# Rescheduling of constant loads, front-end splits, attention steps, mixer norm sums and held-row splits across the engines

A Trainium2 kernel in raw Bass, reviewed for correctness before it was run.

## The reference

~~~python
import jax, jax.numpy as jnp
from jax import lax
import numpy as np
D_MODEL = 1024
BATCH = 1
SEQ = 256
DEPTH = 1
D_MIX = D_MODEL
D_CONV = D_MIX // 2
D_ATTN = D_MIX - D_CONV
CONV_WIDTH = 3
ATTN_HEADS = 8
HEAD_DIM = D_ATTN // ATTN_HEADS
MOBA_BLOCK = 256
MOBA_TOPK = 3
Q_CHUNK = 128
D_PROJ = 3 * D_CONV + 3 * D_ATTN
PEER_HEADS = 8
PEER_NKEYS = 128
PEER_N = PEER_NKEYS * PEER_NKEYS
PEER_DKEY = 256
PEER_TOPK = 16
PEER_CHUNK = 128
EPS = 1e-6
NEG = -1e30
kernel_name = "hymba_conv_moba_peer_block"
def rmsnorm(x, g):
    xf = x.astype(jnp.float32)
    y = xf * lax.rsqrt(jnp.mean(xf * xf, axis=-1, keepdims=True) + EPS)
    return (y * g.astype(jnp.float32)).astype(x.dtype)
def short_conv_mixer(b_gate, c_gate, h, conv_w):
    u = c_gate * h
    y = lax.conv_general_dilated(
        u, conv_w[:, None, :].astype(u.dtype), window_strides=(1,),
        padding=[(CONV_WIDTH - 1, 0)], dimension_numbers=("NWC", "WIO", "NWC"),
        feature_group_count=D_CONV)
    return b_gate * y
def moba_attention(q, k, v):
    b_, s_, h_, hd = q.shape
    nb = -(-s_ // MOBA_BLOCK)
    pad = nb * MOBA_BLOCK - s_
    kp = jnp.pad(k, ((0, 0), (0, pad), (0, 0), (0, 0)))
    vp = jnp.pad(v, ((0, 0), (0, pad), (0, 0), (0, 0)))
    kb = kp.reshape(b_, nb, MOBA_BLOCK, h_, hd).transpose(0, 3, 1, 2, 4)
    vb = vp.reshape(b_, nb, MOBA_BLOCK, h_, hd).transpose(0, 3, 1, 2, 4)
    k_mean = jnp.mean(kb.astype(jnp.float32), axis=3)
    qh = q.transpose(0, 2, 1, 3)
    gate = jnp.einsum("bhsd,bhnd->bhsn", qh.astype(jnp.float32), k_mean)
    own = jnp.arange(s_, dtype=jnp.int32) // MOBA_BLOCK
    past = jnp.arange(nb, dtype=jnp.int32)[None, :] < own[:, None]
    gate = jnp.where(past[None, None], gate, NEG)
    k_sel = min(MOBA_TOPK, nb)
    _, sel = lax.top_k(gate, k_sel)
    valid = sel < own[None, None, :, None]
    nc = s_ // Q_CHUNK
    q_c = qh.reshape(b_, h_, nc, Q_CHUNK, hd).transpose(0, 2, 1, 3, 4).reshape(b_ * nc, h_, Q_CHUNK, hd)
    sel_c = sel.reshape(b_, h_, nc, Q_CHUNK, k_sel).transpose(0, 2, 1, 3, 4).reshape(b_ * nc, h_, Q_CHUNK, k_sel)
    val_c = valid.reshape(b_, h_, nc, Q_CHUNK, k_sel).transpose(0, 2, 1, 3, 4).reshape(b_ * nc, h_, Q_CHUNK, k_sel)
    b_idx = jnp.repeat(jnp.arange(b_, dtype=jnp.int32), nc)
    c_idx = jnp.tile(jnp.arange(nc, dtype=jnp.int32), b_)
    scale = 1.0 / math_sqrt(hd)
    def step(args):
        qc, selc, validc, bi, ci = args
        kbb = kb[bi]
        vbb = vb[bi]
        k_g = jax.vmap(lambda kh, sh: kh[sh])(kbb, selc)
        v_g = jax.vmap(lambda vh, sh: vh[sh])(vbb, selc)
        q_pos = ci * Q_CHUNK + jnp.arange(Q_CHUNK, dtype=jnp.int32)
        own_b = (ci * Q_CHUNK) // MOBA_BLOCK
        k_own = lax.dynamic_index_in_dim(kbb, own_b, axis=1, keepdims=False)
        v_own = lax.dynamic_index_in_dim(vbb, own_b, axis=1, keepdims=False)
        s_sel = jnp.einsum("hqd,hqkjd->hqkj", qc, k_g).astype(jnp.float32) * scale
        s_sel = jnp.where(validc[..., None], s_sel, NEG).reshape(h_, Q_CHUNK, k_sel * MOBA_BLOCK)
        s_own = jnp.einsum("hqd,hjd->hqj", qc, k_own).astype(jnp.float32) * scale
        k_pos = own_b * MOBA_BLOCK + jnp.arange(MOBA_BLOCK, dtype=jnp.int32)
        s_own = jnp.where(k_pos[None, None, :] <= q_pos[None, :, None], s_own, NEG)
        p = jax.nn.softmax(jnp.concatenate([s_sel, s_own], axis=-1), axis=-1)
        p_sel = p[..., : k_sel * MOBA_BLOCK].reshape(h_, Q_CHUNK, k_sel, MOBA_BLOCK).astype(v.dtype)
        p_own = p[..., k_sel * MOBA_BLOCK:].astype(v.dtype)
        return (jnp.einsum("hqkj,hqkjd->hqd", p_sel, v_g)
                + jnp.einsum("hqj,hjd->hqd", p_own, v_own))
    o = lax.map(step, (q_c, sel_c, val_c, b_idx, c_idx))
    o = o.reshape(b_, nc, h_, Q_CHUNK, hd).transpose(0, 1, 3, 2, 4)
    return o.reshape(b_, s_, h_ * hd)
def math_sqrt(n):
    return float(np.sqrt(n))
def peer_ffn(x, w_query, sub_keys1, sub_keys2, expert_down, expert_up):
    b_, s_, d_ = x.shape
    t = b_ * s_
    half = PEER_DKEY // 2
    def step(xc):
        qry = (xc @ w_query).reshape(PEER_CHUNK, PEER_HEADS, PEER_DKEY)
        s1 = jnp.einsum("chd,hnd->chn", qry[..., :half], sub_keys1).astype(jnp.float32)
        s2 = jnp.einsum("chd,hnd->chn", qry[..., half:], sub_keys2).astype(jnp.float32)
        v1, i1 = lax.top_k(s1, PEER_TOPK)
        v2, i2 = lax.top_k(s2, PEER_TOPK)
        cand = (v1[..., :, None] + v2[..., None, :]).reshape(PEER_CHUNK, PEER_HEADS, PEER_TOPK * PEER_TOPK)
        cidx = (i1[..., :, None] * PEER_NKEYS + i2[..., None, :]).reshape(PEER_CHUNK, PEER_HEADS, PEER_TOPK * PEER_TOPK)
        top_s, pos = lax.top_k(cand, PEER_TOPK)
        eidx = jnp.take_along_axis(cidx, pos, axis=-1)
        g = jax.nn.softmax(top_s, axis=-1).astype(xc.dtype)
        u = expert_down[eidx]
        act = jax.nn.gelu(jnp.einsum("chkd,cd->chk", u, xc), approximate=False)
        vv = expert_up[eidx]
        return jnp.einsum("chk,chkd->cd", g * act, vv)
    out = lax.map(step, x.reshape(t // PEER_CHUNK, PEER_CHUNK, d_))
    return out.reshape(b_, s_, d_)
def setup_inputs(seed: int = 0) -> dict:
    key = jax.random.key(seed)
    ks = jax.random.split(key, 16)
    f32 = jnp.float32
    nrm = lambda k, shape, sc: jax.random.normal(k, shape, f32) * sc
    gain = lambda k, n: 1.0 + 0.02 * jax.random.normal(k, (DEPTH, n), f32)
    return {
        "x": jax.random.normal(ks[0], (BATCH, SEQ, D_MODEL), f32),
        "norm_mix_g": gain(ks[1], D_MODEL),
        "w_in": nrm(ks[2], (DEPTH, D_MODEL, D_PROJ), D_MODEL ** -0.5),
        "conv_w": nrm(ks[3], (DEPTH, CONV_WIDTH, D_CONV), CONV_WIDTH ** -0.5),
        "norm_conv_out_g": gain(ks[4], D_CONV),
        "norm_attn_out_g": gain(ks[5], D_ATTN),
        "w_out": nrm(ks[6], (DEPTH, D_MIX, D_MODEL), D_MIX ** -0.5),
        "norm_ffn_g": gain(ks[7], D_MODEL),
        "peer_w_query": nrm(ks[8], (DEPTH, D_MODEL, PEER_HEADS * PEER_DKEY), D_MODEL ** -0.5),
        "peer_sub_keys1": nrm(ks[9], (DEPTH, PEER_HEADS, PEER_NKEYS, PEER_DKEY // 2), (PEER_DKEY // 2) ** -0.5),
        "peer_sub_keys2": nrm(ks[10], (DEPTH, PEER_HEADS, PEER_NKEYS, PEER_DKEY // 2), (PEER_DKEY // 2) ** -0.5),
        "peer_down": nrm(ks[11], (DEPTH, PEER_N, D_MODEL), D_MODEL ** -0.5),
        "peer_up": nrm(ks[12], (DEPTH, PEER_N, D_MODEL), 0.5),
        "final_norm_g": 1.0 + 0.02 * jax.random.normal(ks[13], (D_MODEL,), f32),
    }
def reference(x, norm_mix_g, w_in, conv_w, norm_conv_out_g, norm_attn_out_g, w_out,
              norm_ffn_g, peer_w_query, peer_sub_keys1, peer_sub_keys2, peer_down,
              peer_up, final_norm_g):
    b_, s_, _ = x.shape
    for l in range(DEPTH):
        h = rmsnorm(x, norm_mix_g[l])
        proj = h @ w_in[l]
        b_gate, c_gate, h_c, q, k, v = jnp.split(
            proj, [D_CONV, 2 * D_CONV, 3 * D_CONV, 3 * D_CONV + D_ATTN, 3 * D_CONV + 2 * D_ATTN], axis=-1)
        y_conv = short_conv_mixer(b_gate, c_gate, h_c, conv_w[l])
        y_attn = moba_attention(q.reshape(b_, s_, ATTN_HEADS, HEAD_DIM),
                                k.reshape(b_, s_, ATTN_HEADS, HEAD_DIM),
                                v.reshape(b_, s_, ATTN_HEADS, HEAD_DIM))
        mixed = jnp.concatenate([rmsnorm(y_conv, norm_conv_out_g[l]),
                                 rmsnorm(y_attn, norm_attn_out_g[l])], axis=-1)
        x = x + mixed @ w_out[l]
        x = x + peer_ffn(rmsnorm(x, norm_ffn_g[l]), peer_w_query[l], peer_sub_keys1[l],
                         peer_sub_keys2[l], peer_down[l], peer_up[l])
    return rmsnorm(x, final_norm_g)
_drawn_inputs = setup_inputs
def setup_inputs(seed=0):
    import zlib
    import numpy as np
    out = dict(_drawn_inputs(seed))
    spreads = {}
    factors = {}
    for name, (base, spread) in spreads.items():
        noise = np.random.default_rng([zlib.crc32(name.encode()), seed]).standard_normal(out[name].shape)
        drawn = base * np.exp(spread * noise) if base else spread * noise
        out[name] = __import__('jax').numpy.asarray(drawn.astype(out[name].dtype))
    for name, factor in factors.items():
        out[name] = (out[name] * factor).astype(out[name].dtype)
    return out
~~~

## The kernel before

This version passed the check below.

Parts that the change does not touch are left out, as marked.

~~~python
import concourse.bass as bass
from concourse import mybir
from contextlib import ExitStack
P = 128
T = 256
TT = T // P
D = 1024
KC = D // P
HEADS, HD = 8, 64
NKEYS = 128
PH, TOPK = 8, 16
EPS = 1e-6
NEG = -1e30
LOWEST = -3.4e38
QK0, V0, CONV0, WOUT0, WQ0, DOWN0 = 0, 8, 12, 24, 32, 48
EARLY = 32
HELD = 8
AHEAD = EARLY + HELD
HELD0 = DOWN0 + EARLY
PAIR0 = DOWN0 + AHEAD
PAIRS = NKEYS - AHEAD
UP0 = PAIR0 + 2 * PAIRS
BLOCKS = UP0 + AHEAD
RING = 4
POOL0 = WQ0 + RING
MIXED_LO = UP0 + RING
QUAD = 4
GROUPS = T // QUAD
SPAN = GROUPS // HELD
BY_POOL = QUAD - 1
PIECES = SPAN // 2
LOOK = 2
(ACT_V, ACT_ROOT_MIXER, ACT_EXP, ACT_PICKED) = range(1, 5)
(X_MIXED, X_MIXED_B, PICKED_SCORES) = range(1, 4)
NORM_X, NORM_X_MIXED, NORM_FINAL = range(3)
SPLIT_X, SPLIT_MIXER, SPLIT_X_MIXED = 0, 4, 12
PE_NORMS, PE_PICKED = range(1, 3)
DVE_PICKED = 62
# ... lines 39 to 42 left out
POOL_SPLITS = [sum(split_by_pool(m) for m in range(n + 1)) for n in range(BLOCKS)]
def pool_splits(n):
    return POOL_SPLITS[n]
def raw_use(n):
    if n < HELD0:
        return n // RING + 1
# ... lines 49 to 53 left out
def block_kernel(nc, x, stream, keys, columns, consts, final_g, x_mixed_dram, out):
    f32, f32r, u32, bf16 = mybir.dt.float32, mybir.dt.float32r, mybir.dt.uint32, mybir.dt.bfloat16
    ALU, ACT, AX = mybir.AluOpType, mybir.ActivationFunctionType, mybir.AxisListType
    ctx = ExitStack()
    with ctx:
        def sb(name, shape, dt=f32):
            return ctx.enter_context(nc.sbuf_tensor(name, shape, dt))
        def sem(name):
            return ctx.enter_context(nc.semaphore(name))
# ... lines 63 to 79 left out
        stats = sb("stats", [P, 60])
        def view(at, *shape):
            n = 1
            for s in shape:
# ... lines 84 to 111 left out
        x_scaled = view(26624, TT, D)
        square_x = view(24576, TT, D)
        x_mixed = view(28672, TT, D)
        x_sb = view(30720, TT, D)
        lookup = view(30720, PH * TOPK, TOPK)
        mixer_sq = view(18432, KC, T)
        top1 = small[:, 0:512].rearrange("p (t h k) -> p t h k", t=TT, k=TOPK)
        top1_at = small[:, 512:1024].bitcast(u32).rearrange("p (t h k) -> p t h k", t=TT, k=TOPK)
        pos = small[:, 1024:1152].bitcast(u32)
        picked = small[:, 1152:1920].rearrange("p (c t k) -> p c t k", c=3, t=TT)
        final_gain = view(0, D)
        result = view(D, TT, D)
        final_sq = [view(3 * D, D), view(4 * D, D)]
        x_again = view(20 * T, TT, D)
        hot_w = raw[:, 2:4, :].rearrange("p a (b u n) -> p (a b) u n", b=2, u=QUAD)
        hot_j = [w.rearrange("p a (u n) -> p (a u) n", n=NKEYS) for w in (w_hi[:, :, :], w_lo[:, :, :])]
        hot_j += [hi[:, 2, b * QUAD * NKEYS:(b + 1) * QUAD * NKEYS].rearrange("p (u n) -> p u n", n=NKEYS)
                  for b in range(2)]
        root, rstd, eps = stats[:, 2:4], stats[:, 4:6], stats[:, 48:49]
# ... lines 131 to 136 left out
        scales = stats[:, 6:6 + 2 * SPAN].rearrange("p (a g) -> p a g", g=SPAN)
        g_mix, g_out, g_ffn = cols[:, 0:8], cols[:, 8:16], cols[:, 16:24]
        conv_w = cols[:, 24:36].rearrange("p (c w) -> p c w", w=3)
        acc = ctx.enter_context(nc.psum_tensor("acc", [P, 4, 512], f32))
        front = ctx.enter_context(nc.psum_tensor("front", [P, 4, 512], f32))
        work, proj = [front[:, b, :] for b in range(2)], [front[:, 2 + b, :] for b in range(2)]
        def acc_view(k):
            return acc[:, k // 2, (k % 2) * T:(k % 2 + 1) * T]
        def held_view(r, b):
            return acc[:, :, :].rearrange("p a n -> p (a n)")[:, bass.ds(r * T + b * HELD // 2 * T, T)]
        def mixer_hi(c):
            return w_hi[:, c, :] if c < 2 else act_hi[:, c, :]
        def mixer_lo(c):
            return w_lo[:, c, :] if c < 2 else act_lo[:, c, :]
        routed = [bank[:, :] for bank in work + proj]
        x_spilled = sem("x_spilled")
        x_reloaded = sem("x_reloaded")
        turned = sem("turned")
        x_loaded = [sem(f"x_loaded{t}") for t in range(TT)]
        consts_loaded = sem("consts_loaded")
        keys_loaded = sem("keys_loaded")
        gain_loaded = sem("gain_loaded")
        out_stored = sem("out_stored")
        raw_loaded = [sem(f"raw_loaded{s}") for s in range(RING)]
        hi_ready = sem("hi_ready")
        lo_by_pool = sem("lo_by_pool")
        lo_by_dve = sem("lo_by_dve")
# ... lines 164 to 173 left out
        probs_ready = sem("probs_ready")
        turned_ready = sem("turned_ready")
        turned_taken = sem("turned_taken")
        head_ready = sem("head_ready")
        heads_taken = sem("heads_taken")
        c_taken = sem("c_taken")
        conv_squared = sem("conv_squared")
        eps_ready = sem("eps_ready")
        squares_summed = sem("squares_summed")
        root_ready = sem("root_ready")
        scaled_ready = sem("scaled_ready")
        tile_projected = sem("tile_projected")
        act_high = sem("act_high")
        act_split = sem("act_split")
        total_ready = sem("total_ready")
        result_ready = sem("result_ready")
        key_scores = sem("key_scores")
# ... lines 191 to 201 left out
        block = ctx.enter_context(nc.Block())
        def wait_low(eng, n):
            if split_by_pool(n):
                eng.wait_ge(lo_by_pool, pool_splits(n))
            else:
                eng.wait_ge(lo_by_dve, dve_splits(n))
        def piece(q):
            return slice(q * D // PIECES, (q + 1) * D // PIECES)
        @block.sync
        def _(sp):
            def load(n, s):
                sp.dma_start(raw[:, s, :], stream[bass.ds(n, 1), :, :].rearrange("a p n -> (a p) n")
                             ).then_inc(raw_loaded[s], 16)
            def refill(first, last, waits):
                with sp.Fori(0, (last - first) // RING) as r:
                    for s in range(RING):
                        semaphore, start, step = waits(s)
                        sp.wait_ge(semaphore, r * step + start)
                        load(r * RING + (first + s), s)
            def taking_turns(first):
                def waits(s):
                    n = first - RING + s
                    if s % 2 == 0:
                        return lo_by_pool, pool_splits(n), 2
                    return lo_by_dve, dve_splits(n), 2
                return waits
            for t in range(TT):
                sp.dma_start(x_sb[:, t, :], x[t * P:(t + 1) * P, :]).then_inc(x_loaded[t], 16)
            for s in range(RING):
                load(s, s)
            sp.dma_start(keys_sb, keys.rearrange("p (h n) -> p h n", n=NKEYS)).then_inc(keys_loaded, 16)
            refill(RING, CONV0 + RING, taking_turns(RING))
            refill(CONV0 + RING, WOUT0 + RING, lambda s: (lo_by_pool, pool_splits(CONV0 + s), RING))
            refill(WOUT0 + RING, POOL0 + RING, taking_turns(WOUT0 + RING))
            refill(POOL0 + RING, HELD0, lambda s: (lo_by_pool, pool_splits(POOL0 + s), RING))
            for s in range(2):
                wait_low(sp, HELD0 - RING + s)
                load(HELD0 + s, s)
            for n in range(HELD0 + 2, PAIR0 + 2):
                wait_low(sp, n - 2)
                load(n, n % 2)
            sp.wait_ge(router_ready, GROUPS)
            for s in (2, 3):
                load(PAIR0 + s, s)
            refill(PAIR0 + RING, MIXED_LO + RING, taking_turns(PAIR0 + RING))
            rest = BLOCKS - 2 * RING
            def by_dve(first):
                return lambda s: (lo_by_dve, dve_splits(first - RING + s), RING)
            refill(MIXED_LO + RING, rest, by_dve(MIXED_LO + RING))
            sp.wait_ge(w_lo_ready, 28)
            sp.dma_start(final_gain, final_g.partition_broadcast(P)).then_inc(gain_loaded, 16)
# ... lines 253 to 259 left out
        def _(pool):
            def split(n, s):
                pool.wait_ge(hi_ready, n + 1)
                pool.tensor_tensor(lo[:, s, :], raw[:, s, :], hi[:, s, :].bitcast(f32),
                                   ALU.subtract).then_inc(lo_by_pool, 1)
# ... lines 265 to 268 left out
            def every(first, last):
                with pool.Fori(0, (last - first) // RING) as r:
                    for s in range(RING):
                        split(r * RING + (first + s), s)
            every_other(QK0, CONV0)
            every(CONV0, WOUT0)
            every_other(WOUT0, POOL0)
            every(POOL0, HELD0)
            split(HELD0, 0)
            pool.wait_ge(act_step, ACT_PICKED)
            with pool.Fori(0, HELD // RING) as r:
                for b in range(RING):
                    for g in range(SPAN):
                        at = RING * SPAN * r + (b * SPAN + g)
                        pool.wait_ge(hot_ready, at + 1)
                        weight = picked_T[:, 1, bass.ds(at * QUAD, BY_POOL)]
                        pool.tensor_tensor(hot_w[:, g % RING, 0:BY_POOL, :],
                                           hot_i[:, g % RING, :, 0:BY_POOL].rearrange("p n u -> p u n"),
                                           weight.unsqueeze(2).to_broadcast([P, BY_POOL, NKEYS]),
                                           ALU.mult).then_inc(hot_weighted, 1)
                        if g >= PIECES:
                            if g == PIECES:
                                pool.wait_ge(hi_ready, r * RING + (HELD0 + b + 2))
                            s, part = (b + 1) % 2, piece(g - PIECES)
                            done = pool.tensor_tensor(lo[:, s, part], raw[:, s, part], hi[:, s, part].bitcast(f32),
                                                      ALU.subtract)
                            if g == SPAN - 1:
                                done.then_inc(lo_by_pool, 1)
            split(PAIR0 + 2, 2)
            every_other(PAIR0 + RING, MIXED_LO)
        @block.scalar
        def _(act):
            def high(n, s, loaded=None):
                act.wait_ge(raw_loaded[s], 16 * raw_use(n) if loaded is None else loaded)
                act.activation(hi[:, s, :], raw[:, s, :], ACT.Copy).then_inc(hi_ready, 1)
            def highs(first, r, s):
                high(None, s, r * 16 + 16 * raw_use(first + s))
            def norm(which, source, scratch, waits):
                for t in range(TT):
# ... lines 308 to 313 left out
            def transposed_high(gains, first):
                for k in range(KC):
                    act.wait_ge(turned, first + k // 2 + 1)
                    done = act.activation(act_hi[:, k, :], acc_view(k), ACT.Copy, scale=gains[:, k:k + 1])
                    if k % 2:
                        done.then_inc(act_high, 1)
            act.preload_act_table(ACT.Sqrt)
            act.dma_start(cols[:, :], columns).then_inc(consts_loaded, 16)
            act.dma_start(ident[:, :], consts[:, 0:128]).then_inc(consts_loaded, 16)
            act.dma_start(iota[:, :], consts[:, 128:256]).then_inc(consts_loaded, 16)
            act.dma_start(consts_front, consts[:, 256:768]).then_inc(consts_loaded, 16)
            act.wait_ge(eps_ready, 1)
            norm(NORM_X, lambda t: x_sb[:, t, :], lambda t: square_x[:, t, :], [(x_loaded[t], 16) for t in range(TT)])
            high(0, 0)
            high(1, 1)
            high(2, 2)
            high(3, 3)
            act.wait_ge(consts_loaded, 64)
            transposed_high(g_mix, 0)
            with act.Fori(0, (V0 - QK0) // RING) as r:
                for s in range(RING):
                    act.wait_ge(block_used, r * RING + (s + 1))
                    act.activation(qk_T[:, bass.ds(r * RING + s, 1), :], proj[s % 2][:, 0:T].unsqueeze(1),
                                   ACT.Copy).then_inc(proj_taken, 1)
                    highs(RING, r, s)
            for n in range(V0, CONV0):
                act.wait_ge(block_used, n + 1)
                if n == CONV0 - 1:
                    act.activation(v_sb, acc[:, 0:2, :], ACT.Copy).then_inc(act_step, 1)
                high(n + RING, n % RING)
            def mixer_high(c):
                if c < 4:
                    act.wait_ge(conv_taken, 2 * c + 2)
                act.activation(mixer_hi(c), mixer_T[:, c, :], ACT.Copy, scale=g_out[:, c:c + 1]).then_inc(act_high, 1)
            for st in range(WOUT0 - CONV0):
                n, c = CONV0 + st, st // 3
                act.wait_ge(block_used, n + 1)
                if st % 3 == 0:
                    if c >= 2:
                        act.wait_ge(conv_taken, 2 * (c - 2) + 1)
                    act.activation(c_gate[:, c % 2, :], proj[n % 2][:, 0:T], ACT.Copy).then_inc(proj_taken, 1)
                if st < HEADS:
                    b = st % 2
                    act.wait_ge(masked_ready, st + 1)
                    if st >= 2:
                        act.wait_ge(turned_ready, st - 1)
                    act.activation(probs[:, b, 0:P], masked[:, b, 0:P], ACT.Exp,
                                   bias=neg_max[:, b, 0:1], accum_out=prob_sum[:, b, 0:1])
                    act.activation(probs[:, b, P:384], masked[:, b, P:384], ACT.Exp,
                                   bias=neg_max[:, b, 1:2], accum_out=prob_sum[:, b, 1:2]
                                   ).then_inc(exp_ready, 1)
                high(n + RING, n % RING)
                if 2 <= st < HEADS + 2:
                    h = st - 2
                    act.wait_ge(turned_ready, h + 1)
                    if h >= 2:
                        act.wait_ge(head_ready, h - 1)
                    act.activation(probs_T[:, h % 2, :], acc[:, 2 + h % 2, 0:384], ACT.Copy
                                   ).then_inc(turned_taken, 1)
                if 3 <= st < HEADS + 3 and st % 2 == 0:
                    h = st - 3
                    act.wait_ge(head_ready, h + 1)
                    act.activation(mixer_T[:, 4 + h // 2, :], acc[:, (h // 2) % 2, 0:T], ACT.Copy)
                    act.activation(mixer_sq[:, 4 + h // 2, :], acc[:, (h // 2) % 2, 0:T], ACT.Square
                                   ).then_inc(heads_taken, 1)
                if st == HEADS:
                    act.preload_act_table(ACT.Sqrt)
                if st >= WOUT0 - CONV0 - 2:
                    mixer_high(st - (WOUT0 - CONV0 - 2))
            for c in range(2, KC):
                mixer_high(c)
            for c in range(4):
                act.activation(mixer_sq[:, c, :], mixer_T[:, c, :], ACT.Square).then_inc(conv_squared, 1)
            for k in range(KC - 1):
                act.wait_ge(block_used, WOUT0 + k + 1)
                high(WOUT0 + RING + k, k % RING)
                if k == 1:
                    act.wait_ge(pe_step, PE_NORMS)
                    act.activation(root_mixer, work[0][:, 0:2 * TT], ACT.Sqrt, bias=eps,
                                   scale=1.0 / 512).then_inc(act_step, 1)
            norm(NORM_X_MIXED, lambda t: x_mixed[:, t, :], lambda t: square_x[:, t, :],
                 [(dve_ready, X_MIXED + t) for t in range(TT)])
            act.dma_start(x_mixed_dram.rearrange("(t p) n -> p t n", p=P), x_mixed).then_inc(x_spilled, 16)
            transposed_high(g_ffn, KC // 2)
            act.wait_ge(block_used, WQ0)
            high(WQ0 + RING - 1, RING - 1)
            def key_scores_out(q):
                for t in range(TT):
                    act.wait_ge(key_scores, TT * q + t + 1)
                    act.activation(scores[:, t, 4 * q:4 * q + 4, :],
                                   work[t][:, :].rearrange("p (h n) -> p h n", n=NKEYS),
                                   ACT.Copy).then_inc(key_scores_taken, 1)
            for k in range(DOWN0 - WQ0):
                act.wait_ge(block_used, WQ0 + k + 1)
                act.activation(query_T[:, k, :], proj[k % 2][:, 0:T], ACT.Copy).then_inc(proj_taken, 1)
                high(WQ0 + k + RING, k % RING)
                if k >= 6 and k % 4 == 2:
                    key_scores_out((k - 6) // 4)
# ... lines 412 to 419 left out
            for s in range(RING):
# ... lines 421 to 428 left out
                if s == RING - 2:
                    act.wait_ge(pe_step, PE_PICKED)
                    act.activation(picked_i[:, :], work[0][:, 0:T], ACT.Copy)
                    act.activation(picked_T[:, 0, :], work[0][:, T:2 * T], ACT.Copy)
                    act.activation(picked_T[:, 1, :], work[1][:, 0:T], ACT.Copy).then_inc(act_step, 1)
            act.wait_ge(x_spilled, 16)
            def weight(g, s, scale):
                act.wait_ge(hot_ready, g + 1)
                act.activation(hot_w[:, s, BY_POOL, :], hot_i[:, s, :, BY_POOL], ACT.Copy,
                               scale=scale).then_inc(hot_weighted_act, 1)
            def held_row(r, b, last=False):
                count = SPAN - LOOK if last else SPAN
                ahead = picked_T[:, 1, bass.ds(r * (2 * SPAN * QUAD) + (b * SPAN + LOOK) * QUAD, count * QUAD)]
                act.activation(scales[:, b, 0:count], ahead.rearrange("p (g u) -> p g u", u=QUAD)[:, :, BY_POOL],
                               ACT.Copy).then_inc(scales_ready, 1)
                act.wait_ge(scales_ready, r * 2 + (b + 1))
                for g in range(SPAN):
                    at = r * (2 * SPAN) + (b * SPAN + g)
                    if g < PIECES:
                        slot = (b + 1) % 2
                        if g == 0:
                            act.wait_ge(raw_loaded[slot], r * 16 + 16 * raw_use(HELD0 + b + 1))
                        done = act.activation(hi[:, slot, piece(g)], raw[:, slot, piece(g)], ACT.Copy)
                        if g == PIECES - 1:
                            done.then_inc(hi_ready, 1)
                    if g < count:
                        weight(at + LOOK, (g + LOOK) % RING, scales[:, b, g:g + 1])
                    act.wait_ge(router_ready, at + 1)
                    act.activation(experts[:, EARLY:NKEYS, bass.ds(at * QUAD, QUAD)]
                                   .rearrange("p i u -> p u i"),
                                   routed[g % RING].rearrange("p (u i) -> p u i", i=NKEYS)[:, :, EARLY:NKEYS],
                                   ACT.Copy).then_inc(router_act, 1)
                act.wait_ge(block_used, r * 2 + (HELD0 + b + 1))
                act.activation(held_view(r, b), held_view(r, b), ACT.Gelu).then_inc(proj_taken, 1)
            for g in range(LOOK):
# ... lines 464 to 467 left out
            held_row(HELD // 2 - 1, 0)
            held_row(HELD // 2 - 1, 1, True)
            high(PAIR0 + 1, 1)
            def weight_high(m, b, ready):
                act.wait_ge(w_ready, ready)
                act.activation(w_hi[:, b, :].unsqueeze(1), experts[:, m, :], ACT.Copy).then_inc(w_hi_ready, 1)
            for b in range(2):
                weight_high(slice(b, b + 1), b, b + 1)
# ... lines 476 to 499 left out
        def _(dve):
# ... lines 501 to 505 left out
            def low(n, s):
                dve.wait_ge(hi_ready, n + 1)
                dve.tensor_tensor(lo[:, s, :], raw[:, s, :], hi[:, s, :].bitcast(f32),
                                  ALU.subtract).then_inc(lo_by_dve, 1)
            def scaled(which, source):
                for t in range(TT):
                    dve.wait_ge(root_ready, TT * which + t + 1)
                    link(dve.reciprocal(rstd[:, t:t + 1], root[:, t:t + 1]))
                    dve.tensor_scalar(x_scaled[:, t, :], source[:, t, :], rstd[:, t:t + 1], None,
                                      ALU.mult).then_inc(scaled_ready, 1)
            def transposed_low(gains, first):
# ... lines 517 to 520 left out
                    if k % 2:
                        done.then_inc(act_split, 1)
            dve.memset(eps, EPS).then_inc(eps_ready, 1)
            scaled(NORM_X, x_sb)
            dve.memset(padded[:, :, 0:2], 0.0)
            low(1, 1)
            low(3, 3)
            transposed_low(g_mix, SPLIT_X)
            for n in range(5, CONV0, 2):
                low(n, n % RING)
            def mixer_low_part(c):
                dve.wait_ge(act_high, SPLIT_MIXER + c + 1)
                dve.scalar_tensor_tensor(mixer_lo(c), mixer_T[:, c, :], g_out[:, c:c + 1],
                                         mixer_hi(c).bitcast(f32), ALU.mult, ALU.subtract).then_inc(act_split, 1)
            for st in range(WOUT0 - CONV0 + 1):
                n, c = CONV0 + st, st // 3
                if 1 <= st <= HEADS:
                    h = st - 1
                    b = h % 2
                    dve.wait_ge(exp_ready, h + 1)
                    link(dve.reciprocal(prob_inv[:, b, :], prob_sum[:, b, :]))
                    dve.tensor_scalar(probs[:, b, 0:P], probs[:, b, 0:P], prob_inv[:, b, 0:1], None, ALU.mult)
                    dve.tensor_scalar(probs[:, b, P:384], probs[:, b, P:384], prob_inv[:, b, 1:2], None,
                                      ALU.mult).then_inc(probs_ready, 1)
                if st == WOUT0 - CONV0:
                    break
                if st % 3 == 1:
# ... lines 548 to 552 left out
                    dve.wait_ge(conv_taken, 2 * c + 1)
                    link(dve.tensor_scalar(taps[:, b, 0, :], padded[:, b, 2:T + 2], conv_w[:, c, 2:3], None, ALU.mult))
                    link(dve.scalar_tensor_tensor(taps[:, b, 1, :], padded[:, b, 1:T + 1], conv_w[:, c, 1:2],
                                                  taps[:, b, 0, :], ALU.mult, ALU.add))
                    link(dve.scalar_tensor_tensor(taps[:, b, 2, :], padded[:, b, 0:T], conv_w[:, c, 0:1],
                                                  taps[:, b, 1, :], ALU.mult, ALU.add))
                if st % 3 == 2:
                    dve.wait_ge(block_used, n + 1)
                    dve.tensor_tensor(mixer_T[:, c, :], proj[n % 2][:, 0:T], taps[:, c % 2, 2, :],
                                      ALU.mult).then_inc(conv_taken, 1)
                if st < HEADS:
                    b = st % 2
                    dve.wait_ge(scores_ready, st + 1)
                    if st >= 2:
                        dve.wait_ge(exp_ready, st - 1)
                    link(dve.scalar_tensor_tensor(masked[:, b, :], work[b][:, 0:384], float(HD) ** -0.5,
                                                  mask, ALU.mult, ALU.add))
                    dve.reduce_max(neg_max[:, b, 0:1], masked[:, b, 0:P], AX.X, negate=True)
                    dve.reduce_max(neg_max[:, b, 1:2], masked[:, b, P:384], AX.X, negate=True
                                   ).then_inc(masked_ready, 1)
                if n + RING >= WOUT0 and n % 2:
                    low(n + RING, n % RING)
                if st >= WOUT0 - CONV0 - 2:
                    mixer_low_part(st - (WOUT0 - CONV0 - 2))
            for c in range(2, KC):
                mixer_low_part(c)
            low(WOUT0 + RING + 1, 1)
            dve.wait_ge(act_step, ACT_ROOT_MIXER)
            link(dve.reciprocal(rstd_mixer, root_mixer))
            low(WOUT0 + RING + 3, 3)
            def normed(t, half, banks, added):
                return dve.scalar_tensor_tensor(
                    x_mixed[:, t, :].rearrange("p (a n) -> p a n", a=2), banks[:, 2 * t:2 * t + 2, :],
                    rstd_mixer[:, half * TT + t:half * TT + t + 1],
                    added[:, t, :].rearrange("p (a n) -> p a n", a=2), ALU.mult, ALU.add)
            dve.wait_ge(block_used, WOUT0 + 4)
            for t in range(TT):
                link(normed(t, 0, acc, x_sb))
            low(WQ0 + 1, 1)
            for t in range(TT):
# ... lines 593 to 601 left out
            def step(done):
                taken[0] += 1
                done.then_inc(topk_step, 1)
                return taken[0]
            def top16(values, left, best, at, rows):
                first = [step(dve.max(best[:, h, 0:8], values[:, h, :])) for h in range(rows)]
                for h in range(rows):
# ... lines 609 to 672 left out
            dve.wait_ge(act_step, ACT_PICKED)
            dve.wait_ge(lo_by_pool, pool_splits(HELD0 - 1))
            for s in range(RING):
                hots(s, s)
# ... lines 677 to 716 left out
        def _(pe):
            def rows_product(s, target, split=None):
                for k in range(KC):
                    if split is not None and k % 2 == 0:
# ... lines 721 to 726 left out
            def token_product(left_hi, left_lo, right, target, width, start, stop, tiles=range(TT)):
                for t in tiles:
                    part = slice(t * P, (t + 1) * P)
                    for left, rights in ((left_hi, (hi, lo)), (left_lo, (hi,))):
                        for r in rights:
                            for half in range(width):
                                done = pe.matmul(target(t, half), left[:, part], right(r, half),
                                                 start=start and left is left_hi and r is hi,
                                                 stop=stop and left is left_lo)
                return done
            def transposes(which):
                for t in range(TT):
                    pe.wait_ge(scaled_ready, TT * which + t + 1)
                    for k in range(KC):
                        done = pe.transpose(acc_view(k)[:, t * P:(t + 1) * P],
                                            x_scaled[:, t, k * P:(k + 1) * P], ident[:, :])
                        if t == TT - 1 and k % 2:
                            done.then_inc(turned, 1)
            pe.wait_ge(consts_loaded, 64)
            transposes(NORM_X)
            for n in range(QK0, V0):
                wait_low(pe, n)
                if n >= 2:
                    pe.wait_ge(proj_taken, n - 1)
                rows_product(n % RING, proj[n % 2][:, 0:T], SPLIT_X if n == 0 else None).then_inc(block_used, 1)
            for n in range(V0, CONV0):
                wait_low(pe, n)
                s = n % RING
                for c in range(2):
                    k = 2 * (n - V0) + c
                    done = token_product(act_hi[:, k, :], act_lo[:, k, :],
                                         lambda r, half: r[:, s, c * 512:(c + 1) * 512],
                                         lambda t, half: acc[:, t, :], 1, k == 0, k == KC - 1)
                done.then_inc(block_used, 1)
            for st in range(WOUT0 - CONV0):
                n, c = CONV0 + st, st // 3
                wait_low(pe, n)
                if st >= 2:
# ... lines 765 to 780 left out
                if 2 <= st < HEADS + 2:
                    h = st - 2
                    pe.wait_ge(probs_ready, h + 1)
                    if h >= 2:
                        pe.wait_ge(turned_taken, h - 1)
                    for b in range(3):
                        done = pe.transpose(acc[:, 2 + h % 2, b * P:(b + 1) * P],
                                            probs[:, h % 2, b * P:(b + 1) * P], ident[:, :])
                    done.then_inc(turned_ready, 1)
                if 3 <= st < HEADS + 3:
                    h = st - 3
                    pe.wait_ge(turned_taken, h + 1)
                    if h == 0:
                        pe.wait_ge(act_step, ACT_V)
                    if h >= 4 and h % 2 == 0:
                        pe.wait_ge(heads_taken, h // 2 - 1)
                    rows = slice(HD * (h % 2), HD * (h % 2) + HD)
                    target = acc[rows, (h // 2) % 2, :]
                    vh = v_sb[:, :, h * HD:(h + 1) * HD]
                    pe.matmul(target[:, 0:P], vh[:, 0, :], probs_T[:, h % 2, 0:P], start=True, stop=True)
                    pe.matmul(target[:, P:T], vh[:, 0, :], probs_T[:, h % 2, P:2 * P], start=True, stop=False)
                    pe.matmul(target[:, P:T], vh[:, 1, :], probs_T[:, h % 2, 2 * P:384], start=False,
                              stop=True).then_inc(head_ready, 1)
            def mixer_sums():
                pe.wait_ge(conv_squared, 4)
                for half in range(2):
                    for t in range(TT):
                        at = half * TT + t
                        for c in range(4):
                            done = pe.matmul(work[0][:, at:at + 1], mixer_sq[:, 4 * half + c, t * P:(t + 1) * P],
                                             ones[:, 0:1], start=(c == 0), stop=(c == 3))
                done.then_inc(pe_step, 1)
            pe.wait_ge(heads_taken, 4)
            for n in range(WOUT0, WQ0):
                wait_low(pe, n)
                s, c = n % RING, n - WOUT0
                pe.wait_ge(act_split, SPLIT_MIXER + c + 1)
                if c == 4:
                    pe.wait_ge(act_step, ACT_ROOT_MIXER)
                banks = front if c >= 4 else acc
                for t in range(TT):
                    done = token_product(mixer_hi(c), mixer_lo(c),
                                         lambda r, half: r[:, s, half * 512:(half + 1) * 512],
                                         lambda t, half: banks[:, 2 * t + half, :], 2, c % 4 == 0, c % 4 == 3, [t])
                    if c == KC - 1 and t < TT - 1:
                        done.then_inc(tile_projected, 1)
                done.then_inc(block_used, 1)
                if c == 1:
                    mixer_sums()
            transposes(NORM_X_MIXED)
            def key_products(q):
                pe.wait_ge(proj_taken, 12 + 4 * q + 4)
                for t in range(TT):
                    if q:
                        pe.wait_ge(key_scores_taken, TT * (q - 1) + t + 1)
                    for h in range(4):
                        row = 4 * q + h
                        done = pe.matmul(work[t][:, h * NKEYS:(h + 1) * NKEYS],
                                         query_T[:, row, t * P:(t + 1) * P], keys_sb[:, row, :],
                                         start=True, stop=True)
                    done.then_inc(key_scores, 1)
            pe.wait_ge(keys_loaded, 16)
            for k in range(DOWN0 - WQ0):
                wait_low(pe, WQ0 + k)
                pe.wait_ge(proj_taken, 12 + k - 1)
                rows_product(k % RING, proj[k % 2][:, 0:T], SPLIT_X_MIXED if k == 0 else None
                             ).then_inc(block_used, 1)
                if k >= 5 and k % 4 == 1:
# ... lines 849 to 855 left out
            for s in range(RING):
                if s == RING - 1:
# ... lines 858 to 862 left out
                    done.then_inc(pe_step, 1)
                pe.wait_ge(lo_by_pool, pool_splits(HELD0 - RING + s))
                pe.wait_ge(proj_taken, 28 + EARLY - RING + s - 1)
                rows_product(s, proj[s % 2][:, 0:T]).then_inc(block_used, 1)
            with pe.Fori(0, HELD // RING) as r:
                for b in range(RING):
                    for g in range(SPAN):
                        if g == 0:
                            pe.wait_ge(lo_by_pool, r * RING + pool_splits(HELD0 + b))
                            pe.wait_ge(proj_taken, r * RING + (28 + EARLY + b - 1))
                        part, row = slice(g * P, (g + 1) * P), held_view(r * 2 + b // 2, b % 2)
# ... lines 874 to 920 left out
            for s in range(RING):
# ... lines 922 to 925 left out
                else:
                    for t in range(TT):
                        up(s, s % 2, True, [t]).then_inc(total_ready, 1)
def columns_of(w, first, count):
    part = w[:, first:first + count * P].reshape(KC, P, count, P)
    return part.transpose(2, 1, 0, 3).reshape(count, P, D)
def kernel(x, norm_mix_g, w_in, conv_w, norm_conv_out_g, norm_attn_out_g, w_out, norm_ffn_g, peer_w_query,
# ... lines 933 to 962 left out
    consts = np.concatenate([np.eye(P), np.tile(n, (P, 1)), future, np.zeros((P, P)), future, np.ones((P, P))],
# ... lines 964 to 969 left out
    args = [nc.dram_tensor(f"in_{k}", a.shape, mybir.dt.from_np(a.dtype), kind="ExternalInput").ap()
            for k, a in arrays.items()]
    args.append(nc.dram_tensor("x_mixed_dram", (T, D), mybir.dt.float32, kind="Internal").ap())
    args.append(nc.dram_tensor("out_x", (T, D), mybir.dt.float32, kind="ExternalOutput").ap())
# ... lines 974 to 977 left out
~~~

## The change

The change shortens waits on the critical path of the block. The identity matrix and the gain columns get their own semaphores so that the first transposes start early, and the transposed activations are split before the third and fourth weight blocks. In the attention steps the Scalar engine evacuates the transposed probabilities and the heads before it splits the next weight block. The mixer's sums of squares are folded over channel blocks on the Vector engine, leaving four single matmuls, and each held row's high half is written in one instruction so that Pool can spread its low half over the odd groups.

~~~diff
--- before.py
+++ after.py
@@ -114,8 +114,9 @@
         x_mixed = view(28672, TT, D)
         x_sb = view(30720, TT, D)
         lookup = view(30720, PH * TOPK, TOPK)
         mixer_sq = view(18432, KC, T)
+        square_sums = view(20480, 2, T)
         top1 = small[:, 0:512].rearrange("p (t h k) -> p t h k", t=TT, k=TOPK)
         top1_at = small[:, 512:1024].bitcast(u32).rearrange("p (t h k) -> p t h k", t=TT, k=TOPK)
         pos = small[:, 1024:1152].bitcast(u32)
         picked = small[:, 1152:1920].rearrange("p (c t k) -> p c t k", c=3, t=TT)
@@ -152,8 +153,10 @@
         x_spilled = sem("x_spilled")
         x_reloaded = sem("x_reloaded")
         turned = sem("turned")
         x_loaded = [sem(f"x_loaded{t}") for t in range(TT)]
+        ident_loaded = sem("ident_loaded")
+        cols_loaded = sem("cols_loaded")
         consts_loaded = sem("consts_loaded")
         keys_loaded = sem("keys_loaded")
         gain_loaded = sem("gain_loaded")
         out_stored = sem("out_stored")
@@ -180,8 +183,9 @@
         conv_squared = sem("conv_squared")
         eps_ready = sem("eps_ready")
         squares_summed = sem("squares_summed")
         root_ready = sem("root_ready")
+        sums_ready = sem("sums_ready")
         scaled_ready = sem("scaled_ready")
         tile_projected = sem("tile_projected")
         act_high = sem("act_high")
         act_split = sem("act_split")
@@ -204,10 +208,8 @@
             if split_by_pool(n):
                 eng.wait_ge(lo_by_pool, pool_splits(n))
             else:
                 eng.wait_ge(lo_by_dve, dve_splits(n))
-        def piece(q):
-            return slice(q * D // PIECES, (q + 1) * D // PIECES)
         @block.sync
         def _(sp):
             def load(n, s):
                 sp.dma_start(raw[:, s, :], stream[bass.ds(n, 1), :, :].rearrange("a p n -> (a p) n")
@@ -228,10 +230,10 @@
             for t in range(TT):
                 sp.dma_start(x_sb[:, t, :], x[t * P:(t + 1) * P, :]).then_inc(x_loaded[t], 16)
             for s in range(RING):
                 load(s, s)
+            refill(RING, CONV0 + RING, taking_turns(RING))
             sp.dma_start(keys_sb, keys.rearrange("p (h n) -> p h n", n=NKEYS)).then_inc(keys_loaded, 16)
-            refill(RING, CONV0 + RING, taking_turns(RING))
             refill(CONV0 + RING, WOUT0 + RING, lambda s: (lo_by_pool, pool_splits(CONV0 + s), RING))
             refill(WOUT0 + RING, POOL0 + RING, taking_turns(WOUT0 + RING))
             refill(POOL0 + RING, HELD0, lambda s: (lo_by_pool, pool_splits(POOL0 + s), RING))
             for s in range(2):
@@ -285,12 +287,12 @@
                         pool.tensor_tensor(hot_w[:, g % RING, 0:BY_POOL, :],
                                            hot_i[:, g % RING, :, 0:BY_POOL].rearrange("p n u -> p u n"),
                                            weight.unsqueeze(2).to_broadcast([P, BY_POOL, NKEYS]),
                                            ALU.mult).then_inc(hot_weighted, 1)
-                        if g >= PIECES:
-                            if g == PIECES:
+                        if g % 2:
+                            if g == 1:
                                 pool.wait_ge(hi_ready, r * RING + (HELD0 + b + 2))
-                            s, part = (b + 1) % 2, piece(g - PIECES)
+                            s, part = (b + 1) % 2, slice(g // 2 * D // PIECES, (g // 2 + 1) * D // PIECES)
                             done = pool.tensor_tensor(lo[:, s, part], raw[:, s, part], hi[:, s, part].bitcast(f32),
                                                       ALU.subtract)
                             if g == SPAN - 1:
                                 done.then_inc(lo_by_pool, 1)
@@ -317,20 +319,20 @@
                     done = act.activation(act_hi[:, k, :], acc_view(k), ACT.Copy, scale=gains[:, k:k + 1])
                     if k % 2:
                         done.then_inc(act_high, 1)
             act.preload_act_table(ACT.Sqrt)
-            act.dma_start(cols[:, :], columns).then_inc(consts_loaded, 16)
-            act.dma_start(ident[:, :], consts[:, 0:128]).then_inc(consts_loaded, 16)
+            act.dma_start(ident[:, :], consts[:, 0:128]).then_inc(ident_loaded, 16)
+            act.dma_start(cols[:, :], columns).then_inc(cols_loaded, 16)
             act.dma_start(iota[:, :], consts[:, 128:256]).then_inc(consts_loaded, 16)
             act.dma_start(consts_front, consts[:, 256:768]).then_inc(consts_loaded, 16)
             act.wait_ge(eps_ready, 1)
             norm(NORM_X, lambda t: x_sb[:, t, :], lambda t: square_x[:, t, :], [(x_loaded[t], 16) for t in range(TT)])
             high(0, 0)
             high(1, 1)
+            act.wait_ge(cols_loaded, 16)
+            transposed_high(g_mix, 0)
             high(2, 2)
             high(3, 3)
-            act.wait_ge(consts_loaded, 64)
-            transposed_high(g_mix, 0)
             with act.Fori(0, (V0 - QK0) // RING) as r:
                 for s in range(RING):
                     act.wait_ge(block_used, r * RING + (s + 1))
                     act.activation(qk_T[:, bass.ds(r * RING + s, 1), :], proj[s % 2][:, 0:T].unsqueeze(1),
@@ -351,8 +353,15 @@
                 if st % 3 == 0:
                     if c >= 2:
                         act.wait_ge(conv_taken, 2 * (c - 2) + 1)
                     act.activation(c_gate[:, c % 2, :], proj[n % 2][:, 0:T], ACT.Copy).then_inc(proj_taken, 1)
+                if 2 <= st < HEADS + 2:
+                    h = st - 2
+                    act.wait_ge(turned_ready, h + 1)
+                    if h >= 2:
+                        act.wait_ge(head_ready, h - 1)
+                    act.activation(probs_T[:, h % 2, :], acc[:, 2 + h % 2, 0:384], ACT.Copy
+                                   ).then_inc(turned_taken, 1)
                 if st < HEADS:
                     b = st % 2
                     act.wait_ge(masked_ready, st + 1)
                     if st >= 2:
@@ -361,22 +370,15 @@
                                    bias=neg_max[:, b, 0:1], accum_out=prob_sum[:, b, 0:1])
                     act.activation(probs[:, b, P:384], masked[:, b, P:384], ACT.Exp,
                                    bias=neg_max[:, b, 1:2], accum_out=prob_sum[:, b, 1:2]
                                    ).then_inc(exp_ready, 1)
-                high(n + RING, n % RING)
-                if 2 <= st < HEADS + 2:
-                    h = st - 2
-                    act.wait_ge(turned_ready, h + 1)
-                    if h >= 2:
-                        act.wait_ge(head_ready, h - 1)
-                    act.activation(probs_T[:, h % 2, :], acc[:, 2 + h % 2, 0:384], ACT.Copy
-                                   ).then_inc(turned_taken, 1)
                 if 3 <= st < HEADS + 3 and st % 2 == 0:
                     h = st - 3
                     act.wait_ge(head_ready, h + 1)
                     act.activation(mixer_T[:, 4 + h // 2, :], acc[:, (h // 2) % 2, 0:T], ACT.Copy)
                     act.activation(mixer_sq[:, 4 + h // 2, :], acc[:, (h // 2) % 2, 0:T], ACT.Square
                                    ).then_inc(heads_taken, 1)
+                high(n + RING, n % RING)
                 if st == HEADS:
                     act.preload_act_table(ACT.Sqrt)
                 if st >= WOUT0 - CONV0 - 2:
                     mixer_high(st - (WOUT0 - CONV0 - 2))
@@ -386,9 +388,9 @@
                 act.activation(mixer_sq[:, c, :], mixer_T[:, c, :], ACT.Square).then_inc(conv_squared, 1)
             for k in range(KC - 1):
                 act.wait_ge(block_used, WOUT0 + k + 1)
                 high(WOUT0 + RING + k, k % RING)
-                if k == 1:
+                if k == 2:
                     act.wait_ge(pe_step, PE_NORMS)
                     act.activation(root_mixer, work[0][:, 0:2 * TT], ACT.Sqrt, bias=eps,
                                    scale=1.0 / 512).then_inc(act_step, 1)
             norm(NORM_X_MIXED, lambda t: x_mixed[:, t, :], lambda t: square_x[:, t, :],
@@ -443,15 +445,10 @@
                                ACT.Copy).then_inc(scales_ready, 1)
                 act.wait_ge(scales_ready, r * 2 + (b + 1))
                 for g in range(SPAN):
                     at = r * (2 * SPAN) + (b * SPAN + g)
-                    if g < PIECES:
-                        slot = (b + 1) % 2
-                        if g == 0:
-                            act.wait_ge(raw_loaded[slot], r * 16 + 16 * raw_use(HELD0 + b + 1))
-                        done = act.activation(hi[:, slot, piece(g)], raw[:, slot, piece(g)], ACT.Copy)
-                        if g == PIECES - 1:
-                            done.then_inc(hi_ready, 1)
+                    if g == 0:
+                        high(None, (b + 1) % 2, r * 16 + 16 * raw_use(HELD0 + b + 1))
                     if g < count:
                         weight(at + LOOK, (g + LOOK) % RING, scales[:, b, g:g + 1])
                     act.wait_ge(router_ready, at + 1)
                     act.activation(experts[:, EARLY:NKEYS, bass.ds(at * QUAD, QUAD)]
@@ -523,16 +520,17 @@
             dve.memset(eps, EPS).then_inc(eps_ready, 1)
             scaled(NORM_X, x_sb)
             dve.memset(padded[:, :, 0:2], 0.0)
             low(1, 1)
+            transposed_low(g_mix, SPLIT_X)
             low(3, 3)
-            transposed_low(g_mix, SPLIT_X)
             for n in range(5, CONV0, 2):
                 low(n, n % RING)
             def mixer_low_part(c):
                 dve.wait_ge(act_high, SPLIT_MIXER + c + 1)
                 dve.scalar_tensor_tensor(mixer_lo(c), mixer_T[:, c, :], g_out[:, c:c + 1],
                                          mixer_hi(c).bitcast(f32), ALU.mult, ALU.subtract).then_inc(act_split, 1)
+            dve.wait_ge(consts_loaded, 32)
             for st in range(WOUT0 - CONV0 + 1):
                 n, c = CONV0 + st, st // 3
                 if 1 <= st <= HEADS:
                     h = st - 1
@@ -575,8 +573,13 @@
                 if st >= WOUT0 - CONV0 - 2:
                     mixer_low_part(st - (WOUT0 - CONV0 - 2))
             for c in range(2, KC):
                 mixer_low_part(c)
+            dve.wait_ge(conv_squared, 4)
+            for half in range(2):
+                done = dve.reduce_sum(square_sums[:, half, :],
+                                      mixer_sq[:, 4 * half:4 * half + 4, :].rearrange("p c t -> p t c"), AX.X)
+            done.then_inc(sums_ready, 1)
             low(WOUT0 + RING + 1, 1)
             dve.wait_ge(act_step, ACT_ROOT_MIXER)
             link(dve.reciprocal(rstd_mixer, root_mixer))
             low(WOUT0 + RING + 3, 3)
@@ -741,9 +744,9 @@
                         done = pe.transpose(acc_view(k)[:, t * P:(t + 1) * P],
                                             x_scaled[:, t, k * P:(k + 1) * P], ident[:, :])
                         if t == TT - 1 and k % 2:
                             done.then_inc(turned, 1)
-            pe.wait_ge(consts_loaded, 64)
+            pe.wait_ge(ident_loaded, 16)
             transposes(NORM_X)
             for n in range(QK0, V0):
                 wait_low(pe, n)
                 if n >= 2:
@@ -801,15 +804,15 @@
                     pe.matmul(target[:, P:T], vh[:, 0, :], probs_T[:, h % 2, P:2 * P], start=True, stop=False)
                     pe.matmul(target[:, P:T], vh[:, 1, :], probs_T[:, h % 2, 2 * P:384], start=False,
                               stop=True).then_inc(head_ready, 1)
             def mixer_sums():
-                pe.wait_ge(conv_squared, 4)
+                pe.wait_ge(consts_loaded, 32)
+                pe.wait_ge(sums_ready, 1)
                 for half in range(2):
                     for t in range(TT):
                         at = half * TT + t
-                        for c in range(4):
-                            done = pe.matmul(work[0][:, at:at + 1], mixer_sq[:, 4 * half + c, t * P:(t + 1) * P],
-                                             ones[:, 0:1], start=(c == 0), stop=(c == 3))
+                        done = pe.matmul(work[0][:, at:at + 1], square_sums[:, half, t * P:(t + 1) * P],
+                                         ones[:, 0:1], start=True, stop=True)
                 done.then_inc(pe_step, 1)
             pe.wait_ge(heads_taken, 4)
             for n in range(WOUT0, WQ0):
                 wait_low(pe, n)
@@ -824,9 +827,9 @@
                                          lambda t, half: banks[:, 2 * t + half, :], 2, c % 4 == 0, c % 4 == 3, [t])
                     if c == KC - 1 and t < TT - 1:
                         done.then_inc(tile_projected, 1)
                 done.then_inc(block_used, 1)
-                if c == 1:
+                if c == 2:
                     mixer_sums()
             transposes(NORM_X_MIXED)
             def key_products(q):
                 pe.wait_ge(proj_taken, 12 + 4 * q + 4)
~~~

## The check

The check is the build for the chip, then a run in the instruction-level simulator with its race detector on. The run must end, and the outputs must be finite and agree with the reference within bounds. The ways it can end:

A. it passes
B. a data race: two accesses to the same memory (SBUF, PSUM or DRAM) that nothing orders, a PSUM bank conflict among them
C. a semaphore race: a wait that different increments can meet, or an increment or clear that is not ordered with a wait and can change what the wait sees
D. deadlock or hang: instructions wait on each other for ever, whether the build finds the cycle, the simulator stops, or the run times out
E. NaN or inf turns up in an output or on the way
F. wrong values: finite, but they differ from the reference by more than the check allows
G. a read of memory that was never written or still holds another tile's data, or an access out of bounds
H. the build refuses the kernel: no space, an operand or instruction that the hardware rules do not allow, or a check of the builder such as low-precision accumulation
I. the chip stops the program with an error

## The review, before the run

**Constant loads.** `consts_loaded` now counts two DMAs, and both remaining waits ask for 32, the full total. `ident` is guarded by `pe.wait_ge(ident_loaded, 16)`. `cols` is guarded on ACT by `act.wait_ge(cols_loaded, 16)`. DVE reaches `cols` through `act_high`, which follows that wait. `mask` and `iota` on DVE follow `dve.wait_ge(consts_loaded, 32)`. `ones` on PE follows its own wait in `mixer_sums`. A leftover wait for 64 in the omitted code would hang, but no visible line has one.

**Front.** `high` still runs 0, 1, 2, 3, so `hi_ready` keeps its meaning. `transposed_high` needs only `turned`, which needs `scaled_ready` and `ident`. Neither needs block 2 or 3, so there is no cycle. Loading `keys_sb` later is safe because PE waits for `keys_loaded`.

**Attention steps on ACT.**
- At step st the `probs_T` copy needs `turned_ready` st-1, from PE step st. That needs `probs_ready` st-1, from DVE step st-1, and so `exp_ready` st-1, from ACT step st-2.
- The wait `head_ready` h-1 is met by PE step st-1.
- On even steps, `head_ready` h+1 = st-2 comes from PE step st, which needs `turned_taken` st-2 from ACT step st-1.
- `high(n + RING)` now comes last, but PE needs that block only at step st+4. DVE's `low(n + RING)` at steps 9 and 11 follows everything ACT needs from DVE in that step.
- Reuse of `probs`, `probs_T` and the `acc` banks keeps the same guards.

**Mixer sums.**
- DVE reads `mixer_sq` after `conv_squared` 4. The attention half was written earlier on ACT, so that increment covers it too.
- The reduction takes [P, 256, 4] to [P, 256] in fp32. The increment sits on the second reduction and PE waits `sums_ready` 1.
- Each PE column is one `start=True, stop=True` matmul. The skill's PSUM page says a first matmul clears written bits, not data, so the four columns of `work[0]` survive each other.
- Moving to c == 2 and k == 2 is consistent. Block 28, used at c == 4, was raised at k == 0. DVE's `low(29)` comes before its `ACT_ROOT_MIXER` wait. `front` is reused only after `pe.wait_ge(act_step, ACT_ROOT_MIXER)`.

**Address of `square_sums`.** It covers 20480 to 20992, directly after `mixer_sq` (18432 + 2048) and below `square_x` at 24576. Some views are not shown. Anything consumed by then (probabilities, q/k) may share it safely, since `conv_squared` follows those uses. Live `keys_sb` or `ones` there would hurt. This place deserves the least trust.

**Held rows.**
- ACT overwrites all of `hi[:, slot, :]` at g == 0. The previous row ended with `act.wait_ge(block_used, r * 2 + (HELD0 + b + 1))`, so the slot's old block is finished. The old first piece needed the same guard.
- `hi_ready` still rises once per block, and the `raw_loaded` value is unchanged.
- Pool's pieces fall at g = 1, 3, 5, 7 with g // 2 = 0 to 3, covering all 1024 columns. g == 7 carries the increment.
- Pool now waits at g == 1 instead of 4, until ACT enters that row. ACT enters after PE finishes the previous row. ACT itself weights only up to `at + LOOK`, so PE cannot need more than two groups ahead. Pool has issued weights for groups 0 and 1 of the new row before it waits, so no cycle closes.
- Pool's writes to `lo` follow `hi_ready`, which follows `block_used`, so PE has finished the old `lo`.

**Numerics and build.** Only the order of an fp32 sum changes. Three more semaphores fit easily. `piece` has no visible remaining caller.

Chances: A 82%, B 5%, C 1%, D 4%, E 1%, F 3%, G 1%, H 3%, I 0%.

Forecast: A

## The result

The version passed the check.

## Which parts matter

Each of these was run through the same check:

- the change without its part at lines 321 to 372 (from `act.dma_start(cols[:, :], columns).then_inc(consts_loaded, 16)`) of the kernel before: deadlocked ("DeadlockException: Deadlock detected! / simulate(): machine quiescent with 26 timeline(s) still parked — deadlock: /   core 0 I-1000: parked on DeviceAcquire { device: Engine { engine: Activation, component: WAIT_STAGE }, role: OTHER, parts: DeviceParts { mask: 65535, mode: 0 } }")
- the change without its part at lines 745 to 828 (from `pe.wait_ge(consts_loaded, 64)`) of the kernel before: deadlocked ("DeadlockException: Deadlock detected! / simulate(): machine quiescent with 28 timeline(s) still parked — deadlock: /   core 0 I-1000: parked on DeviceAcquire { device: Engine { engine: Activation, component: WAIT_STAGE }, role: OTHER, parts: DeviceParts { mask: 65535, mode: 0 } }")

## Why

Read against the code, the two runs with a part left out both come down to one piece of the change: the split of the constant loads across three semaphores.

**Constant loads.** ACT now raises `ident_loaded` once, `cols_loaded` once and `consts_loaded` twice, so the totals are 16, 16 and 32. Each printed wait asks for the full total: `pe.wait_ge(ident_loaded, 16)`, `act.wait_ge(cols_loaded, 16)`, and 32 on DVE and in `mixer_sums`.

- With the PE part left out, PE's first statement is again `pe.wait_ge(consts_loaded, 64)`. ACT's DMAs come earlier in ACT's code and add only 32, so nothing can meet the wait.
- ACT passes `cols_loaded`, enters `transposed_high(g_mix, 0)` and waits on `turned`. PE would raise `turned` for the first time in `transposes(NORM_X)`, which follows the unmet wait. The run deadlocked.
- With the ACT part left out, all four DMAs raise `consts_loaded` again. PE's first statement is `pe.wait_ge(ident_loaded, 16)`, and no instruction raises that semaphore. ACT passes its wait for 64 and four `high` calls, then waits on `turned` as before. This run also deadlocked.

Both messages name an Activation instruction parked on the engine's wait stage. That fits ACT backing up behind `turned`, but the messages do not name the semaphore. The left-out parts also hold the attention reordering and the `mixer_sums` move, so neither run tests those alone.

The wait `dve.wait_ge(consts_loaded, 32)` replaces an order that used to come through the waits for 64 on PE and ACT. Without it, nothing visible would order DVE's first read of `mask` after its load (not run).

**Front.** `transposed_high` now precedes `high(2, 2)`. It needs `turned`, which needs `scaled_ready` and `ident`, and neither depends on blocks 2 or 3. The `high` calls keep their order, so `hi_ready` still means n + 1.

**Mixer sums.** DVE reads `mixer_sq` after `dve.wait_ge(conv_squared, 4)`, and PE reads `square_sums` after `pe.wait_ge(sums_ready, 1)`. The reductions stand before `dve.wait_ge(act_step, ACT_ROOT_MIXER)`. Placed after it they would close a cycle: DVE waits for ACT's root, ACT for `PE_NORMS`, PE for `sums_ready` (not run). PE does the sums at c == 2, before its own `ACT_ROOT_MIXER` wait at c == 4; a move to c == 4 would hang (not run).

**Address.** `mixer_sq` ends at 18432 + 8 * 256 = 20480, where `square_sums` begins, and 512 words take it to 20992. The pass shows no conflict with the views not printed.

**Attention steps.** At step st the `probs_T` copy needs `turned_ready` st - 1. That traces back to `exp_ready` st - 1 from ACT step st - 2, so this chain waits on no later ACT instruction. `high(n + RING)` moves behind the copies, but PE uses that block four steps on.

**Held rows.** ACT writes the whole `hi` slot of the next block at g == 0, after the previous row's `block_used` wait. Pool's pieces fall at g = 1, 3, 5 and 7, giving columns 0 to 1024 in steps of 256. The increment sits inside `if g % 2:` at `g == SPAN - 1`, which is 7. On even groups that branch would never be taken and `lo_by_pool` would fall short (not run).

The evidence does not settle which of the remaining parts could be dropped alone, nor whether any wait became shorter.

## On a chip

The second reduction alone raises `sums_ready`, and for the attention half of `mixer_sq` the printed DVE code waits on later ACT increments, not on `heads_taken`, which the writing instructions raise, so both rely on an engine's earlier writes having landed when a later instruction signals. The Trainium skill's page "VectorE: DVE Perf Modes" says the flush between Vector instructions is not a data-visibility fence; it measures reads on the same engine, so what a chip does here is open. Nothing shown measures speed.

## The review in hindsight

The forecast of A was right. The deciding step was the count at the start: "`consts_loaded` now counts two DMAs, and both remaining waits ask for 32, the full total", followed by naming the readers of `ident`, `cols`, `mask` and `ones`. Its remark that "A leftover wait for 64 in the omitted code would hang" describes what the run without the PE part then showed, where exactly such a wait was restored.

It also closed the other likely cycles with step numbers, in the attention steps and in the held rows, where Pool weights groups 0 and 1 before it waits.

One argument rested on a rule that it did not spell out. That `conv_squared` 4 "covers" the attention half of `mixer_sq` assumes that a later ACT increment vouches for earlier ACT writes. The simulator's pass accepts this; the review did not state it as an assumption.

It gave the address of `square_sums` the least trust, because the neighbouring views are not printed. The pass closed that doubt.

## What to carry to other kernels

When loads that shared one semaphore are given several, recount the total of each and compare it with every wait on every engine; the producer's edit and the consumer's edit must go together, as both runs with one side left out deadlocked. Look also for readers that were ordered only through the old wait on another engine, and give them a wait of their own. Where two DMAs can be in flight on one semaphore, ask for its full total, because the Trainium skill's DMA page says that the later one's early counts can meet a lower wait before the earlier one has fully landed.
